# A change to a kernel

A Trainium2 kernel in Tile for eight cores. Each change is traced through the code before it is run; then its result is given, and at the end why.

## The inputs

From the reference program:

~~~python
D_MODEL = 1024
BATCH = 1
SEQ = 1024
DEPTH = 1
HEAD_DIM = 64
N_ATTN_HEADS = 8
ATTN_WIDTH = N_ATTN_HEADS * HEAD_DIM
LRU_WIDTH = D_MODEL - ATTN_WIDTH
N_LRU_BLOCKS = 8
LRU_BLOCK = LRU_WIDTH // N_LRU_BLOCKS
MIX_WIDTH = ATTN_WIDTH + LRU_WIDTH
IN_WIDTH = 3 * ATTN_WIDTH + 2 * LRU_WIDTH
CONV_WIDTH = 4
LRU_C = 8.0
D_FF = 4 * D_MODEL
BLOCK_Q = 128
EPS = 1e-6
kernel_name = 'hymba_style_rglru_stickbreaking_block'
_drawn_inputs = setup_float32
def setup_float32(seed: int = 0) -> dict:
    key = jax.random.key(0)
    ks = jax.random.split(key, 17)
    f32 = jnp.float32
    nrm = lambda kk, shape, s: jax.random.normal(kk, shape, f32) * s
    a0 = jax.random.uniform(ks[10], (DEPTH, LRU_WIDTH), f32, minval=0.9, maxval=0.999)
    return {
        'x': jax.random.normal(ks[0], (BATCH, SEQ, D_MODEL), f32),
        'norm1_g': 1.0 + nrm(ks[1], (DEPTH, D_MODEL), 0.02),
        'w_in': nrm(ks[2], (DEPTH, D_MODEL, IN_WIDTH), D_MODEL ** -0.5),
        'conv_w': nrm(ks[3], (DEPTH, CONV_WIDTH, LRU_WIDTH), CONV_WIDTH ** -0.5),
        'conv_b': nrm(ks[4], (DEPTH, LRU_WIDTH), 0.01),
        'w_rg': nrm(ks[5], (DEPTH, N_LRU_BLOCKS, LRU_BLOCK, LRU_BLOCK), LRU_BLOCK ** -0.5),
        'b_rg': nrm(ks[6], (DEPTH, LRU_WIDTH), 0.01),
        'w_ig': nrm(ks[7], (DEPTH, N_LRU_BLOCKS, LRU_BLOCK, LRU_BLOCK), LRU_BLOCK ** -0.5),
        'b_ig': nrm(ks[8], (DEPTH, LRU_WIDTH), 0.01),
        'lru_lambda': jnp.log(a0) - jnp.log1p(-a0),
        'q_norm_g': 1.0 + nrm(ks[11], (DEPTH, HEAD_DIM), 0.02),
        'k_norm_g': 1.0 + nrm(ks[12], (DEPTH, HEAD_DIM), 0.02),
        'w_out': nrm(ks[13], (DEPTH, MIX_WIDTH, D_MODEL), MIX_WIDTH ** -0.5),
        'norm2_g': 1.0 + nrm(ks[14], (DEPTH, D_MODEL), 0.02),
        'w_up': nrm(ks[15], (DEPTH, D_MODEL, D_FF), D_MODEL ** -0.5),
        'w_down': nrm(ks[16], (DEPTH, D_FF, D_MODEL), D_FF ** -0.5),
    }
def setup_float32(seed=0):
    import zlib
    import numpy as np
    out = dict(_drawn_inputs(seed))
    spreads = {}
    factors = {'norm1_g': 4.154,
     'conv_b': 5.414,
     'b_rg': 33.672,
     'b_ig': 31.594,
     'q_norm_g': 8.0,
     'k_norm_g': 8.0,
     'norm2_g': 9.248}
    for name, (base, spread) in spreads.items():
        noise = np.random.default_rng([zlib.crc32(name.encode()), seed]).standard_normal(out[name].shape)
        drawn = base * np.exp(spread * noise) if base else spread * noise
        out[name] = __import__('jax').numpy.asarray(drawn.astype(out[name].dtype))
    for name, factor in factors.items():
        out[name] = (out[name] * factor).astype(out[name].dtype)
    return out
def setup_inputs():
    return {k: jnp.asarray(v).astype(jnp.bfloat16) for k, v in setup_float32(0).items()}
~~~

## The kernel

This version passes the check below. Lines that stand in the diff are not repeated here, as marked.

~~~python
from contextlib import ExitStack
import concourse.bass as bass
import concourse.tile as tile
from concourse import mybir
F32 = mybir.dt.float32
BF16 = mybir.dt.bfloat16
ALU = mybir.AluOpType
ACT = mybir.ActivationFunctionType
AX = mybir.AxisListType
_N_CORES = 8
EPS = 1e-6
ALL = ("core_a", "core_b", "hbm")
def input_shard_spec():
    return {
        "conv_w": (None, None, ALL),
        "conv_b": (None, ALL),
        "b_rg": (None, ALL),
        "b_ig": (None, ALL),
        "lru_lambda": (None, ALL),
        "w_rg": (None, ALL, None, None),
        "w_ig": (None, ALL, None, None),
        "w_up": (None, None, "hbm"),
        "w_down": (None, "hbm", None),
    }
def rev(ap):
    a = [list(d) for d in ap.ap]
    step, num = a[-1]
    a[-1] = [-step, num]
    return bass.AP(tensor=ap.tensor, offset=ap.offset + step * (num - 1), ap=a)
def kernel(tc, ins, outs):
    nc = tc.nc
    out = outs[0][0]
    x = ins["x"][0]
    w_in = ins["w_in"][0]
    w_out = ins["w_out"][0]
    w_up = ins["w_up"][0]
    w_down = ins["w_down"][0]
    V, S, G, T, Y = nc.vector, nc.scalar, nc.gpsimd, nc.tensor, nc.sync
    with ExitStack() as es:
        cst = es.enter_context(tc.sbuf_pool(name="cst", bufs=1))
        l1 = es.enter_context(tc.sbuf_pool(name="l1", bufs=1))
        wk = es.enter_context(tc.sbuf_pool(name="wk", bufs=2))
# ... lines 43 to 79 stand in the diff
        lnb = cst.tile([128, 1], F32, name="lnb")
        V.memset(lnb[:], 1e-18)
        Ib = []
        for b in range(2):
# ... lines 84 to 99 stand in the diff
        dg = cst.tile([128, 128], BF16, name="dg")
        V.tensor_scalar(out=dg[:], in0=ident[:], scalar1=ss[:, 3:4], scalar2=None, op0=ALU.mult)
        hown = l1.tile([128, 2, 8, 64], BF16, tag="h2", name="hown")
# ... lines 103 to 178 stand in the diff
            V.tensor_reduce(out=st[:, 0, :], in_=sq[:].rearrange("p a (j b) -> p (a j) b", j=2), axis=AX.X, op=ALU.add)
# ... lines 180 to 185 stand in the diff
            for a in range(2):
# ... lines 187 to 196 stand in the diff
                z = ps.tile([128, 512], F32, tag="z", name=f"z{i}_{k0}")
                last = k0 + m == n
                T.matmul(z[:, 0:m], lhsT=qT[:, i * 128:(i + 1) * 128], rhs=kT[:, k0:k0 + m], start=True, stop=not last)
# ... lines 200 to 326 stand in the diff
~~~

## The check

Each version is built for the chip and then run in the instruction-level simulator with its race detector on. The run must end, and the outputs must be finite and agree with the reference within bounds. A version can fail by a data race, a semaphore race, a deadlock, NaN or inf, wrong values, a read of memory that it has not written, or a refusal by the build. The simulator fills memory that was never written with NaN and refuses most reads of bytes that still belong to an earlier tile. Tile gives a tile its slot at its first write; tiles of one tag take their slots in the order in which the code first writes them, while other ready work may be reordered; a deadlock over slots is found when the kernel is built.

## Change 1, to the kernel above

~~~diff
--- before.py
+++ after.py
@@ -43,37 +43,21 @@
         sm = es.enter_context(tc.sbuf_pool(name="sm", bufs=2))
         ps = es.enter_context(tc.psum_pool(name="ps", bufs=2))
         pid_y = Y.partition_id()
-        pid_s = S.partition_id()
-        xown = l1.tile([128, 1024], BF16, tag="x2b", name="xown")
-        for c in range(2):
-            Y.dma_start(out=xown[c * 64:(c + 1) * 64, :], in_=x[bass.ds(pid_y * 64 + c * 512, 64), :])
-        win = cst.tile([128, 8, 5, 64], BF16, name="win")
-        w_in_v = w_in.rearrange("(k p) c -> p k c", p=128)
-        for j in (3, 4, 0, 1, 2):
-            S.dma_start(out=win[:, :, j, :], in_=w_in_v[:, :, bass.ds(pid_s * 64 + j * 512, 64)])
-        prow = cst.tile([26, 128], BF16, name="prow")
-        Y.dma_start(out=prow[0:8, :], in_=ins["norm1_g"][0].rearrange("(r c) -> r c", c=128))
-        def dup(ap):
-            r = ap.shape[0]
-            return ap.unsqueeze(1).to_broadcast([r, 2, 64])
-        def prd(a, b):
-            return prow[a:b, :].rearrange("r (h c) -> r h c", h=2)
-        Y.dma_start(out=prd(16, 20), in_=dup(ins["conv_w"][0]))
-        for r, nm in ((20, "conv_b"), (21, "b_rg"), (22, "b_ig"), (23, "lru_lambda"), (24, "q_norm_g"), (25, "k_norm_g")):
-            Y.dma_start(out=prd(r, r + 1), in_=dup(ins[nm][:, :]))
-        Y.dma_start(out=prow[8:16, :], in_=ins["norm2_g"][0].rearrange("(r c) -> r c", c=128))
-        wrg = cst.tile([128, 128], BF16, name="wrg")
-        wig = cst.tile([128, 128], BF16, name="wig")
-        V.memset(wrg[:], 0.0)
-        V.memset(wig[:], 0.0)
-        for t, nm in ((wrg, "w_rg"), (wig, "w_ig")):
-            for h in range(2):
-                Y.dma_start(out=t[h * 64:(h + 1) * 64, h * 64:(h + 1) * 64], in_=ins[nm][0, 0])
+        es.enter_context(tc.manual_schedule())
+        S.preload_act_table_set("sigmoid_and_others")
+        hT = [cst.tile([128, 8, 8, 64], BF16, name=f"hT{c}") for c in range(2)]
+        mixr = [cst.tile([128, 8, 128], BF16, name=f"mixr{c}") for c in range(2)]
+        res = [[hT[c][:].rearrange("p r k t -> p r (k t)"), cst.tile([128, 8, 512], BF16, name=f"res{c}")[:]] for c in range(2)]
+        shared = [t[:] for t in hT + mixr] + [res[0][1], res[1][1]]
+        cc = es.enter_context(tc.collective(replica_groups=[list(range(8))], shared_outs=shared, sems=8))
+        sems = list(cc.sems)
+        wz = l1.tile([128, 512], BF16, tag="fin", name="wz")
+        V.memset(wz[:], 0.0)
         ident = cst.tile([128, 128], BF16, name="ident")
         mask = cst.tile([128, 128], BF16, name="mask")
         G.memset(ident[:], 1.0)
+        G.memset(mask[:], 0.0)
         G.affine_select(out=ident[:], in_=ident[:], pattern=[[-1, 128]], compare_op=ALU.is_equal, fill=0.0, base=0, channel_multiplier=1)
-        G.memset(mask[:], 0.0)
         G.affine_select(out=mask[:], in_=mask[:], pattern=[[-1, 128]], compare_op=ALU.is_gt, fill=-1e30, base=0, channel_multiplier=1)
         mhalf = cst.tile([128, 4], F32, name="mhalf")
         V.memset(mhalf[:], -0.5)
@@ -84,16 +68,43 @@
             t = cst.tile([128, 1025], F32, name=f"I{b}")
             V.memset(t[:, 1024:1025], 1.0)
             Ib.append(t)
-        hT = [cst.tile([128, 8, 8, 64], BF16, name=f"hT{c}") for c in range(2)]
-        mixr = [cst.tile([128, 8, 128], BF16, name=f"mixr{c}") for c in range(2)]
-        res = [[hT[c][:].rearrange("p r k t -> p r (k t)"), cst.tile([128, 8, 512], BF16, name=f"res{c}")[:]] for c in range(2)]
-        shared = [t[:] for t in hT + mixr] + [res[0][1], res[1][1]]
-        cc = es.enter_context(tc.collective(replica_groups=[list(range(8))], shared_outs=shared, sems=8))
-        sems = list(cc.sems)
+        X = [cst.tile([128, 259], BF16, name=f"X{c}") for c in range(2)]
+        V.memset(X[0][64:128, 0:3], 0.0)
+        wrg = cst.tile([128, 128], BF16, name="wrg")
+        wig = cst.tile([128, 128], BF16, name="wig")
+        V.memset(wrg[:], 0.0)
+        V.memset(wig[:], 0.0)
+        xown = l1.tile([128, 1024], BF16, tag="x2b", name="xown")
+        for c in range(2):
+            Y.dma_start(out=xown[c * 64:(c + 1) * 64, :], in_=x[bass.ds(pid_y * 64 + c * 512, 64), :])
+        prow1 = cst.tile([8, 128], BF16, name="prow1")
+        Y.dma_start(out=prow1[:], in_=ins["norm1_g"][0].rearrange("(r c) -> r c", c=128))
+        win = cst.tile([128, 8, 5, 64], BF16, name="win")
+        w_in_v = w_in.rearrange("(k p) c -> p k c", p=128)
+        for j in (3, 4, 0, 1, 2):
+            Y.dma_start(out=win[:, :, j, :], in_=w_in_v[:, :, bass.ds(pid_y * 64 + j * 512, 64)])
+        def dup(ap):
+            r = ap.shape[0]
+            return ap.unsqueeze(1).to_broadcast([r, 2, 64])
+        prow = cst.tile([18, 128], BF16, name="prow")
+        def prd(a, b):
+            return prow[a:b, :].rearrange("r (h c) -> r h c", h=2)
+        for r, nm in ((12, "conv_b"), (13, "b_rg"), (14, "b_ig"), (15, "lru_lambda"), (16, "q_norm_g"), (17, "k_norm_g")):
+            G.dma_start(out=prd(r, r + 1), in_=dup(ins[nm][:, :]))
+        Y.dma_start(out=prd(8, 12), in_=dup(ins["conv_w"][0]))
+        Y.dma_start(out=prow[0:8, :], in_=ins["norm2_g"][0].rearrange("(r c) -> r c", c=128))
+        for t, nm in ((wrg, "w_rg"), (wig, "w_ig")):
+            for h in range(2):
+                Y.dma_start(out=t[h * 64:(h + 1) * 64, h * 64:(h + 1) * 64], in_=ins[nm][0, 0])
+        def warm(n, nm):
+            t = ps.tile([128, 512], F32, tag="z", name=nm)
+            for _ in range(n):
+                T.matmul(t[:], lhsT=wz[:, 0:128], rhs=wz[:], start=True, stop=True)
+        warm(8, "warm0")
         ss = cst.tile([128, 4], F32, name="ss")
-        jk = cst.tile([128, 1024], BF16, name="jk")
-        S.activation(jk[:, 0:512], xown[:, 0:512], ACT.Square, accum_out=ss[:, 0:1])
-        V.scalar_tensor_tensor(out=jk[:, 512:1024], in0=xown[:, 512:1024], scalar=1.0, in1=xown[:, 512:1024], op0=ALU.mult, op1=ALU.mult, accum_out=ss[:, 1:2])
+        jk = [sm.tile([128, 512], BF16, tag="sq", name=f"jk{b}") for b in range(2)]
+        S.activation(jk[0][:], xown[:, 0:512], ACT.Square, accum_out=ss[:, 0:1])
+        V.scalar_tensor_tensor(out=jk[1][:], in0=xown[:, 512:1024], scalar=1.0, in1=xown[:, 512:1024], op0=ALU.mult, op1=ALU.mult, accum_out=ss[:, 1:2])
         V.tensor_tensor(out=ss[:, 2:3], in0=ss[:, 0:1], in1=ss[:, 1:2], op=ALU.add)
         V.tensor_scalar(out=ss[:, 2:3], in0=ss[:, 2:3], scalar1=1.0 / 1024, scalar2=EPS, op0=ALU.mult, op1=ALU.add)
         G.tensor_tensor(out=ss[:, 3:4], in0=ss[:, 2:3], in1=mhalf[:, 0:1], op=ALU.pow)
@@ -103,76 +114,88 @@
         hps = [ps.tile([128, 4, 2, 64], F32, tag="mm", bufs=3, name=f"hps{b}") for b in range(2)]
         for k in range(8):
             T.matmul(hps[k // 4][:, k % 4].rearrange("p c t -> p (c t)"), lhsT=xown[:, k * 128:(k + 1) * 128], rhs=dg[:], start=True, stop=True)
+        pp1_ps = ps.tile([128, 8], BF16, tag="ms", bufs=1, name="pp1_ps")
+        T.transpose(pp1_ps[:], prow1[:], ident[0:8, 0:8])
+        warm(4, "warm1")
+        pp_ps = ps.tile([128, 18], BF16, tag="ms", bufs=1, name="pp_ps")
+        T.transpose(pp_ps[:], prow[:], ident[0:18, 0:18])
+        warm(8, "warm2")
         for c in range(2):
             V.tensor_copy(out=hown[:, c, 0:4, :], in_=hps[0][:, :, c, :])
             S.copy(hown[:, c, 4:8, :], hps[1][:, :, c, :])
-        for c in range(2):
             inc = cc.remote_dma_broadcast_einops(hT[c][:].rearrange("p r k t -> p r (k t)"), hown[:, c].rearrange("p k t -> p (k t)"), remote_sem=sems[c], repeat="R p f -> S p R f")
             cc.wait_inc(sems[c], inc, acquire=[hT[c][:]])
+        scr = cst.tile([1, 8], BF16, name="scr")
         xo = [cst.tile([128, 1024], BF16, name=f"xo{c}") for c in range(2)]
         wo = cst.tile([128, 8, 1024], BF16, name="wo")
         wu = cst.tile([128, 8, 2048], BF16, name="wu")
         wd = cst.tile([128, 16, 1024], BF16, name="wd")
-        first = hT[0][0:1, 0, 0, 0:1]
-        V.tensor_copy(out=wo[0:1, 0, 0:1], in_=first)
-        V.tensor_copy(out=wo[64:65, 0, 0:1], in_=first)
-        V.tensor_copy(out=wu[0:1, :, 0:1], in_=first.unsqueeze(1).to_broadcast([1, 8, 1]))
-        V.tensor_copy(out=wd[0:1, :, 0:1], in_=first.unsqueeze(1).to_broadcast([1, 16, 1]))
-        for c in range(2):
-            Y.dma_start(out=xo[c][:], in_=x[bass.ds((pid_y // 2) * 128 + c * 512, 128), :])
-        for h in range(2):
-            Y.dma_start(out=wo[h * 64:(h + 1) * 64], in_=w_out[h * 512:(h + 1) * 512, :].rearrange("(k p) d -> p k d", p=64))
-        w_up_v = w_up.rearrange("(k p) f -> p k f", p=128)
-        for k in range(0, 8, 2):
-            Y.dma_start(out=wu[:, k:k + 2, :], in_=w_up_v[:, k:k + 2, :])
-        w_down_v = w_down.rearrange("(m p) d -> p m d", p=128)
-        for m in range(0, 16, 4):
-            Y.dma_start(out=wd[:, m:m + 4], in_=w_down_v[:, m:m + 4])
-        pp_ps = ps.tile([128, 26], BF16, tag="ms", bufs=1, name="pp_ps")
-        T.transpose(pp_ps[:], prow[:], ident[0:26, 0:26])
-        pp = cst.tile([128, 26], F32, name="pp")
+        def load_wu(n):
+            Y.dma_start(out=wu[:, :, n * 512:(n + 1) * 512], in_=w_up.rearrange("(k p) f -> p k f", p=128)[:, :, n * 512:(n + 1) * 512])
+        def load_wd(hf, q):
+            Y.dma_start(out=wd[:, 8 * q:8 * q + 8, hf * 512:(hf + 1) * 512], in_=w_down.rearrange("(m p) d -> p m d", p=128)[:, 8 * q:8 * q + 8, hf * 512:(hf + 1) * 512])
+        def late_weights():
+            Y.dma_start(out=scr[0:1, 1:2], in_=mixr[0][0:1, 0, 0:1])
+            for n in range(1, 4):
+                load_wu(n)
+            for hf in range(2):
+                for q in range(2):
+                    load_wd(hf, q)
+        pp1 = cst.tile([128, 8], F32, name="pp1")
+        V.tensor_copy(out=pp1[:], in_=pp1_ps[:])
+        for k in range(8):
+            V.tensor_scalar(out=win[:, k], in0=win[:, k], scalar1=pp1[:, k:k + 1], scalar2=None, op0=ALU.mult)
+        pp = cst.tile([128, 18], F32, name="pp")
         V.tensor_copy(out=pp[:], in_=pp_ps[:])
-        for k in range(8):
-            V.tensor_scalar(out=win[:, k], in0=win[:, k], scalar1=pp[:, k:k + 1], scalar2=None, op0=ALU.mult)
         gqk = cst.tile([128, 1], F32, name="gqk")
-        V.tensor_tensor(out=gqk[:], in0=pp[:, 24:25], in1=pp[:, 25:26], op=ALU.mult)
+        V.tensor_tensor(out=gqk[:], in0=pp[:, 16:17], in1=pp[:, 17:18], op=ALU.mult)
+        bh = cst.tile([128, 2], F32, name="bh")
+        V.tensor_scalar(out=bh[:], in0=pp[:, 13:15], scalar1=0.5, scalar2=None, op0=ALU.mult)
+        dcv = cst.tile([128, 4, 128], BF16, name="dcv")
+        for k in range(4):
+            V.tensor_scalar(out=dcv[:, k, :], in0=ident[:], scalar1=pp[:, 8 + k:9 + k], scalar2=None, op0=ALU.mult)
         sp2 = cst.tile([128, 1], F32, name="sp2")
-        S.activation(sp2[:], pp[:, 23:24], ACT.Softplus, scale=-1.0)
+        S.activation(sp2[:], pp[:, 15:16], ACT.Softplus, scale=-1.0)
+        S.preload_act_table_set("sigmoid_and_others")
         V.tensor_scalar(out=sp2[:], in0=sp2[:], scalar1=2.0, scalar2=None, op0=ALU.mult)
         nsp4 = cst.tile([128, 1], F32, name="nsp4")
         V.tensor_scalar(out=nsp4[:], in0=sp2[:], scalar1=-2.0, scalar2=None, op0=ALU.mult)
-        bh = cst.tile([128, 2], F32, name="bh")
-        V.tensor_scalar(out=bh[:], in0=pp[:, 21:23], scalar1=0.5, scalar2=None, op0=ALU.mult)
-        dcv = cst.tile([128, 4, 128], BF16, name="dcv")
-        for k in range(4):
-            V.tensor_scalar(out=dcv[:, k, :], in0=ident[:], scalar1=pp[:, 16 + k:17 + k], scalar2=None, op0=ALU.mult)
         vt = cst.tile([128, 8, 64], BF16, name="vt")
         qT = cst.tile([64, 1024], BF16, name="qT")
         kT = cst.tile([64, 1024], BF16, name="kT")
         mix = [cst.tile([128, 4, 2, 128], BF16, name=f"mix{c}") for c in range(2)]
-        X = [cst.tile([128, 259], BF16, name=f"X{c}") for c in range(2)]
-        V.memset(X[0][64:128, 0:3], 0.0)
         gls = [cst.tile([128, 256], BF16, name=f"gl{c}") for c in range(2)]
-        def proj_xg(c):
+        carry = cst.tile([128, 4], F32, name="carry")
+        live = {}
+        def hr(c):
+            for h in range(2):
+                t = wk.tile([128, 8, 4, 64], BF16, tag="hr", name=f"hr{c}{h}")
+                V.tensor_copy(out=t[:], in_=hT[c][:, 4 * h:4 * h + 4].rearrange("p r k t -> p k r t"))
+                live["hr", c, h] = t
+        def xg_mm(c):
             xg = ps.tile([128, 512], F32, tag="mm", bufs=3, name=f"xg{c}")
             for k in range(8):
                 T.matmul(xg[:], lhsT=win[:, k, 3:5, :].rearrange("p j c -> p (j c)"), rhs=hT[c][:, :, k, :], start=(k == 0), stop=(k == 7))
-            Xc = X[c]
-            V.tensor_copy(out=Xc[0:64, 3:259], in_=xg[0:64, 256:512])
+            live["xg", c] = xg
+        def xg_ev(c):
+            Xc, xg = X[c], live["xg", c]
+            V.tensor_copy(out=Xc[0:64, 0:259], in_=xg[0:64, 253:512])
             S.copy(Xc[64:128, 3:259], xg[0:64, 0:256])
-            V.tensor_copy(out=Xc[0:64, 0:3], in_=xg[0:64, 253:256])
             if c == 0:
                 V.tensor_copy(out=X[1][64:128, 0:3], in_=xg[0:64, 509:512])
             S.copy(gls[c][0:64, :], xg[64:128, 256:512])
-            V.tensor_copy(out=gls[c][64:128, :], in_=xg[64:128, 0:256])
-        def proj(c, h):
+            S.copy(gls[c][64:128, :], xg[64:128, 0:256])
+        def qkv_mm(c, h):
             i = 4 * c + 2 * h
-            hr = wk.tile([128, 8, 4, 64], BF16, tag="hr", name=f"hr{i}")
-            V.tensor_copy(out=hr[:], in_=hT[c][:, 4 * h:4 * h + 4].rearrange("p r k t -> p k r t"))
+            t = live["hr", c, h]
             pj = ps.tile([128, 2, 256], F32, tag="mm", bufs=3, name=f"pj{i}")
             for a in range(2):
                 for k in range(8):
-                    T.matmul(pj[:, a, 0:192], lhsT=hr[:, k, 2 * a:2 * a + 2, :].rearrange("p r t -> p (r t)"), rhs=win[:, k, 0:3, :].rearrange("p j c -> p (j c)"), start=(k == 0), stop=(k == 7))
+                    T.matmul(pj[:, a, 0:192], lhsT=t[:, k, 2 * a:2 * a + 2, :].rearrange("p r t -> p (r t)"), rhs=win[:, k, 0:3, :].rearrange("p j c -> p (j c)"), start=(k == 0), stop=(k == 7))
+            live["pj", c, h] = pj
+        def qkv_sq(c, h):
+            i = 4 * c + 2 * h
+            pj = live["pj", c, h]
             sq = sm.tile([128, 2, 128], F32, tag="sq", name=f"sq{i}")
             S.activation(sq[:], pj[:, :, 0:128], ACT.Square)
             st = sm.tile([128, 2, 4], F32, tag="st", name=f"st{i}")
@@ -180,6 +203,10 @@
             V.tensor_scalar(out=st[:, 0, :], in0=st[:, 0, :], scalar1=64.0 * EPS, scalar2=None, op0=ALU.add)
             G.tensor_tensor(out=st[:, 1, :], in0=st[:, 0, :], in1=mhalf[:], op=ALU.pow)
             S.copy(vt[:, i:i + 2, :], pj[:, :, 128:192])
+            live["st", c, h] = st
+        def qk_n(c, h):
+            i = 4 * c + 2 * h
+            pj, st = live["pj", c, h], live["st", c, h]
             qk = sm.tile([128, 2, 2, 64], BF16, tag="qk", name=f"qk{i}")
             V.tensor_tensor(out=qk[:], in0=pj[:, :, 0:128].rearrange("p a (j b) -> p a j b", j=2), in1=st[:, 1, :].rearrange("p (a j) -> p a j", a=2).unsqueeze(3).to_broadcast([128, 2, 2, 64]), op=ALU.mult)
             qkT = ps.tile([128, 2, 128], BF16, tag="ms", bufs=1, name=f"qkT{i}")
@@ -187,10 +214,8 @@
                 T.transpose(qkT[:, a, :], qk[:, a].rearrange("p j b -> p (j b)"), ident[:])
             V.tensor_scalar(out=qT[:, i * 128:(i + 2) * 128], in0=qkT[0:64].rearrange("p a t -> p (a t)"), scalar1=gqk[0:64, :], scalar2=None, op0=ALU.mult)
             S.copy(kT[:, i * 128:(i + 2) * 128], qkT[64:128].rearrange("p a t -> p (a t)"))
-        def attn(i):
-            c = i // 4
+        def Z(i):
             n = (i + 1) * 128
-            o = 1024 - n
             s = wk.tile([128, 1024], F32, tag="s", name=f"s{i}")
             for k0 in range(0, n, 512):
                 m = min(512, n - k0)
@@ -200,127 +225,260 @@
                 if last:
                     T.matmul(z[:, m - 128:m], lhsT=ident[:], rhs=mask[:], start=False, stop=True)
                 S.activation(s[:, k0:k0 + m], z[:, 0:m], ACT.Sigmoid, scale=-8.0)
+            live["s", i] = s
+        def SC(i):
+            n = (i + 1) * 128
+            o = 1024 - n
             I = Ib[i % 2]
-            sr = rev(s[:, 0:n])
+            sr = rev(live["s", i][:, 0:n])
             V.tensor_tensor_scan(out=rev(I[:, o:1024]), data0=sr, data1=sr, initial=1.0, op0=ALU.mult, op1=ALU.min)
             w = wk.tile([128, 1024], BF16, tag="w", name=f"w{i}")
             G.tensor_tensor(out=w[:, 0:n], in0=I[:, o + 1:1025], in1=I[:, o:1024], op=ALU.subtract)
+            live["w", i] = w
+        def W(i, eng=None):
+            w = live["w", i]
             tp = ps.tile([128, 8, 128], BF16, tag="tp", name=f"wtp{i}")
             for k in range(i + 1):
                 T.transpose(tp[:, k, :], w[:, k * 128:(k + 1) * 128], ident[:])
             wT = wk.tile([128, 8, 128], BF16, tag="wT", name=f"wT{i}")
-            if i % 2 == 0:
+            if eng is V:
+                V.tensor_copy(out=wT[:, 0:i + 1], in_=tp[:, 0:i + 1])
+            else:
                 S.copy(wT[:, 0:i + 1], tp[:, 0:i + 1])
-            else:
-                V.tensor_copy(out=wT[:, 0:i + 1], in_=tp[:, 0:i + 1])
+            live["wT", i] = wT
+        def PV(i):
+            c, wT = i // 4, live["wT", i]
             po = ps.tile([64, 128], F32, tag="ms", bufs=1, name=f"po{i}")
             for k in range(i + 1):
                 T.matmul(po[:], lhsT=vt[:, k, :], rhs=wT[:, k, :], start=(k == 0), stop=(k == i))
             S.copy(mix[c][0:64, i % 4, :, :], po[:].unsqueeze(1).to_broadcast([64, 2, 128]))
-        carry = cst.tile([128, 4], F32, name="carry")
-        def lru(c):
+        def lt(nm, c, dt=F32):
+            t = l1.tile([128, 256], dt, tag=nm, name=f"{nm}{c}")
+            live[nm, c] = t
+            return t
+        def lru_u(c):
             gl, Xc = gls[c][:], X[c]
             u_ps = ps.tile([128, 256], F32, tag="mm", bufs=3, name=f"u_ps{c}")
             for k in range(4):
                 T.matmul(u_ps[:], lhsT=dcv[:, k, :], rhs=Xc[:, k:k + 256], start=(k == 0), stop=(k == 3))
-            u = l1.tile([128, 256], BF16, tag="u", name=f"u{c}")
-            S.activation(u[:], u_ps[:], ACT.Identity, bias=pp[:, 20:21])
+            u = lt("u", c, BF16)
+            S.activation(u[:], u_ps[:], ACT.Identity, bias=pp[:, 12:13])
+            g2 = lt("g2", c)
+            S.activation(g2[:], gl, ACT.Square, scale=0.044715 ** 0.5)
+            V.scalar_tensor_tensor(out=g2[:], in0=g2[:], scalar=1.0, in1=gl, op0=ALU.add, op1=ALU.mult)
+        def lru_g(c):
+            u = live["u", c]
             ri = ps.tile([128, 2, 256], F32, tag="mm", bufs=3, name=f"ri{c}")
             T.matmul(ri[:, 0, :], lhsT=wrg[:], rhs=u[:], start=True, stop=True)
             T.matmul(ri[:, 1, :], lhsT=wig[:], rhs=u[:], start=True, stop=True)
-            tr = l1.tile([128, 256], F32, tag="tr", name=f"tr{c}")
-            ti = l1.tile([128, 256], F32, tag="ti", name=f"ti{c}")
-            S.activation(tr[:], ri[:, 0, :], ACT.Tanh, bias=bh[:, 0:1], scale=0.5)
-            S.activation(ti[:], ri[:, 1, :], ACT.Tanh, bias=bh[:, 1:2], scale=0.5)
-            th = l1.tile([128, 256], F32, tag="th", name=f"th{c}")
-            S.activation(th[:], tr[:], ACT.Tanh, bias=sp2[:], scale=sp2[:])
-            l1t = l1.tile([128, 256], F32, tag="l1t", name=f"l1t{c}")
-            l2t = l1.tile([128, 256], F32, tag="l2t", name=f"l2t{c}")
+            S.activation(lt("tr", c)[:], ri[:, 0, :], ACT.Tanh, bias=bh[:, 0:1], scale=0.5)
+            S.activation(lt("ti", c)[:], ri[:, 1, :], ACT.Tanh, bias=bh[:, 1:2], scale=0.5)
+        def lru_t(c):
+            gl = gls[c][:]
+            S.activation(lt("th", c)[:], live["tr", c][:], ACT.Tanh, bias=sp2[:], scale=sp2[:])
+            tg = lt("tg", c)
+            S.activation(tg[:], live["g2", c][:], ACT.Tanh, scale=(2.0 / 3.141592653589793) ** 0.5)
+        def lru_v(c):
+            tg, b = live["tg", c], lt("b", c)
+            V.scalar_tensor_tensor(out=b[:], in0=live["ti", c][:], scalar=1.0, in1=live["u", c][:], op0=ALU.add, op1=ALU.mult)
+            V.scalar_tensor_tensor(out=tg[:], in0=tg[:], scalar=1.0, in1=gls[c][:], op0=ALU.add, op1=ALU.mult)
+        def lru_e(c):
+            th, l1t, l2t, a, sq = live["th", c], lt("l1t", c), lt("l2t", c), lt("a", c), lt("sqt", c)
+            S.preload_act_table_set("natural_log_exp_and_others")
             S.activation(l1t[:], th[:], ACT.Ln, bias=lnb[:])
             S.activation(l2t[:], th[:], ACT.Ln, bias=1.0)
             V.scalar_tensor_tensor(out=l1t[:], in0=l1t[:], scalar=0.5, in1=l2t[:], op0=ALU.mult, op1=ALU.subtract)
-            sq = l1.tile([128, 256], F32, tag="sqt", name=f"sqt{c}")
-            a = l1.tile([128, 256], F32, tag="a", name=f"a{c}")
-            S.activation(sq[:], l1t[:], ACT.Exp)
-            S.activation(a[:], tr[:], ACT.Exp, scale=nsp4[:], bias=nsp4[:])
-            b = l1.tile([128, 256], F32, tag="b", name=f"b{c}")
-            V.scalar_tensor_tensor(out=b[:], in0=ti[:], scalar=1.0, in1=u[:], op0=ALU.add, op1=ALU.mult)
-            V.tensor_tensor(out=b[:], in0=b[:], in1=sq[:], op=ALU.mult)
-            g2 = l1.tile([128, 256], F32, tag="g2", name=f"g2{c}")
-            S.activation(g2[:], gl, ACT.Square, scale=0.044715 ** 0.5)
-            V.scalar_tensor_tensor(out=g2[:], in0=g2[:], scalar=1.0, in1=gl, op0=ALU.add, op1=ALU.mult)
-            tg = l1.tile([128, 256], F32, tag="tg", name=f"tg{c}")
-            S.activation(tg[:], g2[:], ACT.Tanh, scale=(2.0 / 3.141592653589793) ** 0.5)
-            V.scalar_tensor_tensor(out=tg[:], in0=tg[:], scalar=1.0, in1=gl, op0=ALU.add, op1=ALU.mult)
-            h = l1.tile([128, 256], F32, tag="h", name=f"h{c}")
+            S.activation(a[:], live["tr", c][:], ACT.Exp, scale=nsp4[:], bias=nsp4[:])
+        def lru_f(c):
+            S.activation(live["sqt", c][:], live["l1t", c][:], ACT.Exp)
+            S.preload_act_table_set("sigmoid_and_others")
+        def lru_h(c):
+            a, b, sq, tg = live["a", c], live["b", c], live["sqt", c], live["tg", c]
+            V.scalar_tensor_tensor(out=b[:], in0=b[:], scalar=0.5, in1=sq[:], op0=ALU.mult, op1=ALU.mult)
+            h = lt("h", c)
             init = 0.0 if c == 0 else carry[64:128, 1:2]
             V.tensor_tensor_scan(out=h[64:128, :], data0=a[64:128, :], data1=b[64:128, :], initial=init, op0=ALU.mult, op1=ALU.add)
             V.tensor_copy(out=carry[0:64, 0:1], in_=h[64:128, 255:256])
-            V.tensor_tensor_scan(out=h[0:64, :], data0=a[0:64, :], data1=b[0:64, :], initial=carry[0:64, 0:1], op0=ALU.mult, op1=ALU.add)
-            if c == 0:
-                V.tensor_copy(out=carry[64:128, 1:2], in_=h[0:64, 255:256])
             for q in range(2):
-                p0 = 64 * (1 - q)
-                sl = slice(p0, p0 + 64)
+                sl = slice(64 * (1 - q), 64 * (1 - q) + 64)
+                if q == 1:
+                    V.tensor_tensor_scan(out=h[sl, :], data0=a[sl, :], data1=b[sl, :], initial=carry[0:64, 0:1], op0=ALU.mult, op1=ALU.add)
+                    if c == 0:
+                        V.tensor_copy(out=carry[64:128, 1:2], in_=h[0:64, 255:256])
                 for e in range(2):
-                    V.scalar_tensor_tensor(out=mix[c][64:128, 2 * q:2 * q + 2, e, :], in0=h[sl, :].rearrange("p (a b) -> p a b", a=2), scalar=0.5, in1=tg[sl, :].rearrange("p (a b) -> p a b", a=2), op0=ALU.mult, op1=ALU.mult)
+                    (G if q == 0 else V).tensor_tensor(out=mix[c][64:128, 2 * q:2 * q + 2, e, :], in0=h[sl, :].rearrange("p (a b) -> p a b", a=2), in1=tg[sl, :].rearrange("p (a b) -> p a b", a=2), op=ALU.mult)
         def a2a(c):
             inc = cc.remote_dma_broadcast_einops(mixr[c][:], mix[c][:].rearrange("p a b t -> p (a b t)"), remote_sem=sems[2 + c], rearrange="R p (S t) -> S p R t")
             cc.wait_inc(sems[2 + c], inc, acquire=[mixr[c][:]])
-        def mlp(c):
-            mr = mixr[c]
-            x2 = l1.tile([128, 1024], F32, tag="x2", name=f"x2{c}")
-            x2b = l1.tile([128, 1024], BF16, tag="x2b", name=f"x2b{c}")
-            h2 = l1.tile([128, 8, 128], BF16, tag="h2", name=f"h2{c}")
-            s2 = sm.tile([128, 4], F32, tag="s2", name=f"s2{c}")
-            tp = ps.tile([128, 8, 128], BF16, tag="tp", name=f"htp{c}")
-            for hf in range(2):
-                y = ps.tile([128, 512], F32, tag="mm", bufs=3, name=f"y{c}{hf}")
-                sl = slice(hf * 512, hf * 512 + 512)
-                T.matmul(y[:], lhsT=ident[:], rhs=xo[c][:, sl], start=True, stop=False)
+        def y_mm(c, hf):
+            y = ps.tile([128, 512], F32, tag="mm", bufs=3, name=f"y{c}{hf}")
+            sl = slice(hf * 512, hf * 512 + 512)
+            T.matmul(y[:], lhsT=ident[:], rhs=xo[c][:, sl], start=True, stop=False)
+            for k in range(8):
+                T.matmul(y[:], lhsT=mixr[c][:, k, :], rhs=wo[:, k, sl], start=False, stop=(k == 7))
+            if hf == 0:
+                live["x2", c] = l1.tile([128, 1024], F32, tag="x2", name=f"x2{c}")
+                live["x2b", c] = l1.tile([128, 1024], BF16, tag="x2b", name=f"x2b{c}")
+                live["h2", c] = l1.tile([128, 8, 128], BF16, tag="h2", name=f"h2{c}")
+                live["s2", c] = sm.tile([128, 4], F32, tag="s2", name=f"s2{c}")
+            S.copy(live["x2b", c][:, sl], y[:])
+            S.mul(live["x2", c][:, sl], y[:], 0.5)
+        def y_sq(c, hf):
+            sl = slice(hf * 512, hf * 512 + 512)
+            jk = sm.tile([128, 512], BF16, tag="sq", name=f"jk{c}{hf}")
+            S.activation(jk[:], live["x2", c][:, sl], ACT.Square, scale=2.0, accum_out=live["s2", c][:, hf:hf + 1])
+        def y_t(c, hf):
+            if hf == 0:
+                live["htp", c] = ps.tile([128, 8, 128], BF16, tag="tp", name=f"htp{c}")
+            tp, x2b, h2 = live["htp", c], live["x2b", c], live["h2", c]
+            for k in range(4 * hf, 4 * hf + 4):
+                T.transpose(tp[:, k, :], x2b[:, k * 128:(k + 1) * 128], ident[:])
+            V.tensor_tensor(out=h2[:, 4 * hf:4 * hf + 4, :], in0=tp[:, 4 * hf:4 * hf + 4, :], in1=pp[:, 4 * hf:4 * hf + 4].unsqueeze(2).to_broadcast([128, 4, 128]), op=ALU.mult)
+        def up_mm(c, n):
+            h2 = live["h2", c]
+            if n == 0:
+                live["actT", c] = l1.tile([128, 16, 128], BF16, tag="actT", name=f"actT{c}")
+            up = ps.tile([128, 4, 128], F32, tag="mm", bufs=3, name=f"up{c}{n}")
+            for j in range(4):
+                m = 4 * n + j
                 for k in range(8):
-                    T.matmul(y[:], lhsT=mr[:, k, :], rhs=wo[:, k, sl], start=False, stop=(k == 7))
-                V.tensor_copy(out=x2b[:, sl], in_=y[:])
-                S.mul(x2[:, sl], y[:], 0.5)
-                S.activation(jk[:, sl], y[:], ACT.Square, accum_out=s2[:, hf:hf + 1])
-                for k in range(4 * hf, 4 * hf + 4):
-                    T.transpose(tp[:, k, :], x2b[:, k * 128:(k + 1) * 128], ident[:])
-                V.tensor_tensor(out=h2[:, 4 * hf:4 * hf + 4, :], in0=tp[:, 4 * hf:4 * hf + 4, :], in1=pp[:, 8 + 4 * hf:12 + 4 * hf].unsqueeze(2).to_broadcast([128, 4, 128]), op=ALU.mult)
+                    T.matmul(up[:, j, :], lhsT=wu[:, k, m * 128:(m + 1) * 128], rhs=h2[:, k, :], start=(k == 0), stop=(k == 7))
+            live["up", c, n] = up
+        def up_ev(c, n):
+            ru = wk.tile([128, 4, 128], BF16, tag="ru", name=f"ru{c}{n}")
+            S.activation(ru[:], live["up", c, n][:], ACT.Relu)
+            V.tensor_tensor(out=live["actT", c][:, 4 * n:4 * n + 4, :], in0=ru[:], in1=ru[:], op=ALU.mult)
+        def r2_v(c):
+            s2 = live["s2", c]
             r2 = sm.tile([128, 2], F32, tag="r2", name=f"r2{c}")
             V.tensor_tensor(out=r2[:, 0:1], in0=s2[:, 0:1], in1=s2[:, 1:2], op=ALU.add)
             V.tensor_scalar(out=r2[:, 0:1], in0=r2[:, 0:1], scalar1=1.0 / 1024, scalar2=EPS, op0=ALU.mult, op1=ALU.add)
             V.reciprocal(out=r2[:, 1:2], in_=r2[:, 0:1])
-            actT = l1.tile([128, 16, 128], BF16, tag="actT", name=f"actT{c}")
-            for n in range(4):
-                up = ps.tile([128, 4, 128], F32, tag="mm", bufs=3, name=f"up{c}{n}")
-                for j in range(4):
-                    m = 4 * n + j
-                    for k in range(8):
-                        T.matmul(up[:, j, :], lhsT=wu[:, k, m * 128:(m + 1) * 128], rhs=h2[:, k, :], start=(k == 0), stop=(k == 7))
-                ru = wk.tile([128, 4, 128], BF16, tag="ru", name=f"ru{c}{n}")
-                S.activation(ru[:], up[:], ACT.Relu)
-                V.tensor_tensor(out=actT[:, 4 * n:4 * n + 4, :], in0=ru[:], in1=ru[:], op=ALU.mult)
-            for hf in range(2):
-                dn = ps.tile([128, 512], F32, tag="mm", bufs=3, name=f"dn{c}{hf}")
-                sl = slice(hf * 512, hf * 512 + 512)
-                for m in range(16):
-                    T.matmul(dn[:], lhsT=actT[:, m, :], rhs=wd[:, m, sl], start=(m == 0), stop=(m == 15))
-                po = wk.tile([128, 512], BF16, tag="po", name=f"pout{c}{hf}")
-                V.scalar_tensor_tensor(out=po[:], in0=dn[:], scalar=r2[:, 1:2], in1=x2[:, sl], op0=ALU.mult, op1=ALU.add)
-                s = sems[4 + 2 * c + hf]
-                inc = cc.remote_dma_broadcast_einops(res[c][hf], po[:], remote_sem=s, repeat="R p f -> S p R f")
-                cc.wait_inc(s, inc, acquire=[res[c][hf]])
-                rv = res[c][hf].rearrange("p (a b) f -> p a b f", b=2)
-                fin = l1.tile([128, 4, 512], BF16, tag="fin", name=f"fin{c}{hf}")
-                V.tensor_tensor(out=fin[:], in0=rv[:, :, 0], in1=rv[:, :, 1], op=ALU.add)
-                Y.dma_start(out=out[c * 512:(c + 1) * 512, sl].rearrange("(a p) f -> p a f", p=128), in_=fin[:])
+            live["r2", c] = r2
+        def dn_mm(c, hf):
+            sl = slice(hf * 512, hf * 512 + 512)
+            dn = ps.tile([128, 512], F32, tag="mm", bufs=3, name=f"dn{c}{hf}")
+            for m in range(16):
+                T.matmul(dn[:], lhsT=live["actT", c][:, m, :], rhs=wd[:, m, sl], start=(m == 0), stop=(m == 15))
+            po = wk.tile([128, 512], BF16, tag="po", name=f"pout{c}{hf}")
+            V.scalar_tensor_tensor(out=po[:], in0=dn[:], scalar=live["r2", c][:, 1:2], in1=live["x2", c][:, sl], op0=ALU.mult, op1=ALU.add)
+            s = sems[4 + 2 * c + hf]
+            inc = cc.remote_dma_broadcast_einops(res[c][hf], po[:], remote_sem=s, repeat="R p f -> S p R f")
+            cc.wait_inc(s, inc, acquire=[res[c][hf]])
+        def fin(c, hf):
+            sl = slice(hf * 512, hf * 512 + 512)
+            rv = res[c][hf].rearrange("p (a b) f -> p a b f", b=2)
+            f = l1.tile([128, 4, 512], BF16, tag="fin", name=f"fin{c}{hf}")
+            V.tensor_tensor(out=f[:], in0=rv[:, :, 0], in1=rv[:, :, 1], op=ALU.add)
+            Y.dma_start(out=out[c * 512:(c + 1) * 512, sl].rearrange("(a p) f -> p a f", p=128), in_=f[:])
+        hr(0)
+        Y.dma_start(out=scr[0:1, 0:1], in_=live["hr", 0, 0][0:1, 0, 0, 0:1])
         for c in range(2):
-            proj_xg(c)
-            for h in range(2):
-                proj(c, h)
-            lru(c)
-            for i in range(4 * c, 4 * c + 4):
-                attn(i)
-            a2a(c)
-        for c in range(2):
-            mlp(c)
+            Y.dma_start(out=xo[c][:], in_=x[bass.ds((pid_y // 2) * 128 + c * 512, 128), :])
+        for h in range(2):
+            Y.dma_start(out=wo[h * 64:(h + 1) * 64], in_=w_out[h * 512:(h + 1) * 512, :].rearrange("(k p) d -> p k d", p=64))
+        load_wu(0)
+        xg_mm(0)
+        qkv_mm(0, 0)
+        xg_ev(0)
+        qkv_mm(0, 1)
+        qkv_sq(0, 0)
+        lru_u(0)
+        qkv_sq(0, 1)
+        hr(1)
+        xg_mm(1)
+        qk_n(0, 0)
+        lru_g(0)
+        Z(0)
+        Z(1)
+        qk_n(0, 1)
+        SC(0)
+        SC(1)
+        lru_t(0)
+        W(0)
+        Z(2)
+        Z(3)
+        lru_v(0)
+        SC(2)
+        SC(3)
+        W(1)
+        lru_e(0)
+        PV(0)
+        PV(1)
+        lru_f(0)
+        qkv_mm(1, 0)
+        W(2)
+        PV(2)
+        xg_ev(1)
+        W(3)
+        lru_h(0)
+        PV(3)
+        a2a(0)
+        late_weights()
+        qkv_sq(1, 0)
+        qkv_mm(1, 1)
+        lru_u(1)
+        qk_n(1, 0)
+        lru_g(1)
+        qkv_sq(1, 1)
+        Z(4)
+        lru_t(1)
+        qk_n(1, 1)
+        SC(4)
+        Z(5)
+        lru_v(1)
+        lru_e(1)
+        lru_f(1)
+        y_mm(0, 0)
+        y_mm(0, 1)
+        y_t(0, 0)
+        SC(5)
+        y_t(0, 1)
+        y_sq(0, 0)
+        y_sq(0, 1)
+        lru_h(1)
+        up_mm(0, 0)
+        Z(6)
+        W(4)
+        up_ev(0, 0)
+        SC(6)
+        up_mm(0, 1)
+        W(5)
+        PV(4)
+        Z(7)
+        up_ev(0, 1)
+        SC(7)
+        up_mm(0, 2)
+        PV(5)
+        W(6)
+        up_ev(0, 2)
+        up_mm(0, 3)
+        PV(6)
+        W(7)
+        up_ev(0, 3)
+        r2_v(0)
+        PV(7)
+        a2a(1)
+        dn_mm(0, 0)
+        dn_mm(0, 1)
+        y_mm(1, 0)
+        y_mm(1, 1)
+        y_t(1, 0)
+        y_t(1, 1)
+        y_sq(1, 0)
+        y_sq(1, 1)
+        up_mm(1, 0)
+        up_ev(1, 0)
+        fin(0, 0)
+        up_mm(1, 1)
+        up_ev(1, 1)
+        fin(0, 1)
+        up_mm(1, 2)
+        up_ev(1, 2)
+        up_mm(1, 3)
+        up_ev(1, 3)
+        r2_v(1)
+        dn_mm(1, 0)
+        dn_mm(1, 1)
+        fin(1, 0)
+        fin(1, 1)
~~~

### Trace

1. Hunks in order.
 - Hunk 1: `manual_schedule`, a table preload and the collective move to the front. `wz` is new (l1 tag "fin"). The `xown`, `win`, `prow` and `wrg` loads leave this hunk, and `mask`'s memset moves up.
 - Hunk 2: the loads return. `win` goes on Y, `prow1` [8,128] splits off, and `prow` becomes [18,128] with six rows loaded on G. `warm` writes PSUM tag "z". `jk` moves to sm tag "sq".
 - Hunk 3: two tiles of tag "ms" (`pp1_ps`, `pp_ps`), the sends inside the `hown` loop, `scr`, split weight loads, new `pp` columns, and `hr`, `xg_mm`, `xg_ev`, `qkv_mm`, `qkv_sq`.
 - Hunks 4 and 5: `qk_n` and `Z` split off.
 - Hunk 6: `SC`, `W`, `PV`, the `lru_*` pieces, the MLP pieces, and a hand-written interleave.

2. Do the `pp` columns match their rows? `prow[0:8]` is norm2, `prd(8, 12)` is conv_w, and rows 12 to 17 are conv_b, b_rg, b_ig, lambda, q and k. The readers are `8 + k:9 + k` for `dcv`, `12:13` for the `u` bias, `13:15` for `bh`, `15:16` for `sp2`, `16:17` times `17:18` for `gqk`, and `4 * hf:4 * hf + 4` for norm2. All 18 rows are written before the transpose, and `ident[0:18, 0:18]` fits. The transposes output 18 and 8 bf16 elements, both even and step 1, so every pair of 2-byte slots is an aligned word, as the Trainium skill's PSUM page wants.

3. PSUM banks: mm 3, z 2, ms 1, tp 2, total 8. `warm` tiles [128,512] F32 take one bank each. `wz` is memset whole before `lhsT=wz[:, 0:128]`, and nothing reads the results. Three warm tiles rotate over the two z slots on one engine.

4. Can "ms" lock? `pp_ps` is first written before the line `V.tensor_copy(out=pp1[:], in_=pp1_ps[:])`. With one slot, TensorE waits for that copy. Ahead of it on V stand the `hown` copies, which need only `hps` (earlier on TensorE). The wait therefore leads back to completed TensorE work, with no cycle between the engine queues. Afterwards `qkT0`, `qkT2`, `po0`, ... each have their reader in code before the next writer.

5. Tag "mm", three slots: hps0, hps1, xg0, then pj00, pj01, u_ps0, then xg1. `xg_mm(1)` comes before `qk_n(0, 0)`, which holds the last read of pj00. V runs `hr(1)` and then the `qk` multiply; they need hT[1] and `st` from G, neither of which needs a TensorE instruction after xg1. The remaining triples go the same way: ri0 takes pj00's slot, freed by the V multiply of `qk_n(0, 0)`, which needs no transpose issued after ri0. pj10 finds ri0's or pj01's slot freed, the latter by the V multiply of `qk_n(0, 1)`, and pj11 follows `xg_ev(1)`. Later y00, y01, up00 to up03, dn00 and dn01 each have their evacuation queued first or independent of the next matmul.

6. Tag "w", two slots: `SC(3)` writes w3 while w1's reader `W(1)` comes later in code. G waits; TensorE runs `W(0)`, `Z(2)`, `Z(3)`, `W(1)`. The Z matmuls need z slots freed by S sigmoids, whose `s2` and `s3` slots were freed by the scans of `SC(0)` and `SC(1)`. `W(1)` needs w1 and tp slot 2. None of these needs w3. At `SC(6)` w4 has been read by `W(4)`, and at `SC(7)` w5 by `W(5)`. Tag "wT" always has PV of i-2 before W of i.

7. The bufs=1 l1 tags: `tr1` at `lru_g(1)` follows `lru_e(0)`'s `a`; `b1` and `tg1` follow `lru_h(0)`; `x21` at `y_mm(1, 0)` follows both `dn_mm(0, ...)`; `actT1` follows them too. `x2b0` takes xown's bytes and h2 takes hown's, long after their readers. `fin` takes `wz` after the last warm. The `live` keys do not collide: "sqt", "l1t", "st" and "s" stay distinct, and each is stored before it is fetched.

8. Is the RG-LRU algebra unchanged? Formerly 0.5 stood in the mix product. Now `scalar=0.5` scales `b` before the scan. The recurrence is linear from 0.0 and the carry holds the same halved h, so h*tg equals the old 0.5*h*tg. `g2` still precedes `lru_t`. The G product for q=0 reads h and tg at partitions 64 to 127, all in SBUF, which G may access.

9. `Xc[0:64, 0:259]` from `xg[0:64, 253:512]` is 259 columns: 3 of history and 256 of data, equal to the two old copies. `X[0][64:128, 0:3]` is memset, and `X[1][64:128, 0:3]` comes from xg0 columns 509 to 511, before `lru_u(1)`.

10. Norm 2: `x2` holds 0.5*y, and Square with `scale=2.0` gives y squared. Both `y_sq` halves precede `r2_v`.

11. Weights: `load_wu(0)` covers columns 0 to 511, which `up_mm(c, 0)` reads as m=0..3; `late_weights` loads n=1..3. Four `load_wd` calls cover m 0 to 15 by both halves, all coded before `up_mm(0, 1)` and `dn_mm(0, 0)`. The gate on `mixr[0]` holds Y, yet `a2a(0)` is issued earlier on every core, and no core's `a2a(0)` needs `late_weights`.

12. Could a peer's `po` land in hT[0] while it is still read, since `res[0][0]` aliases it? A core sends `po` only after `y_mm(0, ...)` acquired `mixr[0]` from all eight cores. Each core's mix[0] derives from xg0 and, through `PV(3)` and `qkv`, from both `hr` copies; those are all the hT[0] readers. hT[1] is ordered likewise by mixr[1]. Each of the eight semaphores carries one exchange, so no other increment meets a wait.

13. Activation tables: Sigmoid and Tanh share the preloaded set. Ln and Exp run between the `natural_log_exp_and_others` preload in `lru_e` and the return in `lru_f`, with only PV copies between. The Trainium skill's ScalarE page counts copy among the functions that every set carries. Softplus is outside; that page says the back end puts a load before each activation that needs one.

14. Space: the old `jk` (2048 bytes) leaves; `prow1` (256) and `scr` (32 padded) come. The "sq" tag stays at 1024 bytes, since [128,512] bf16 equals [128,2,128] F32. The total shrinks.

15. No fault is found. The riskiest accesses are the slot waits whose freeing read stands later in the code (`pp_ps`, w3). The pp1 copy and `W(1)` close them, each on a queue independent of the waiter. The residual doubt is how the builder treats those waits under `manual_schedule`. The forecast is a pass.

Verdict before the run: it passes the check (chance of passing: 73 in 100).

### Result

The version passed the check.

## Why change 1 passed

A near version failed with a data race:

~~~text
concourse.bass_interp.WorkerRaceCondition: Worker process crashed during simulation: 2 (exit code 1), 3 (exit code 1), 4 (exit code 1), 5 (exit code 1), 6 (exit code 1)
Worker 2 raised bass_rust.RaceCondition: Multi-core race on hT0_114: prior op issued by core 1, current op issued by core 0 (detected on core 1)
WRITE(hT0_114) without proper synchronization with prior op READ(hT0_114) that updates DMAHW6_88 to 32, but this WRITE only waited on DMAHW6_88 >= 16. The prior op is SDMA packets on HWDGE queue of SP (qSPDynamicHW) engines 0 (#14 on engine 0).
[cut]
~~~

From that version to this one:

~~~diff
--- before.py
+++ after.py
@@ -135,10 +135,4 @@
         def load_wd(hf, q):
             Y.dma_start(out=wd[:, 8 * q:8 * q + 8, hf * 512:(hf + 1) * 512], in_=w_down.rearrange("(m p) d -> p m d", p=128)[:, 8 * q:8 * q + 8, hf * 512:(hf + 1) * 512])
-        Y.dma_start(out=scr[0:1, 0:1], in_=hT[0][0:1, 0, 0, 0:1])
-        for c in range(2):
-            Y.dma_start(out=xo[c][:], in_=x[bass.ds((pid_y // 2) * 128 + c * 512, 128), :])
-        for h in range(2):
-            Y.dma_start(out=wo[h * 64:(h + 1) * 64], in_=w_out[h * 512:(h + 1) * 512, :].rearrange("(k p) d -> p k d", p=64))
-        load_wu(0)
         def late_weights():
             Y.dma_start(out=scr[0:1, 1:2], in_=mixr[0][0:1, 0, 0:1])
@@ -379,4 +373,10 @@
             Y.dma_start(out=out[c * 512:(c + 1) * 512, sl].rearrange("(a p) f -> p a f", p=128), in_=f[:])
         hr(0)
+        Y.dma_start(out=scr[0:1, 0:1], in_=live["hr", 0, 0][0:1, 0, 0, 0:1])
+        for c in range(2):
+            Y.dma_start(out=xo[c][:], in_=x[bass.ds((pid_y // 2) * 128 + c * 512, 128), :])
+        for h in range(2):
+            Y.dma_start(out=wo[h * 64:(h + 1) * 64], in_=w_out[h * 512:(h + 1) * 512, :].rearrange("(k p) d -> p k d", p=64))
+        load_wu(0)
         xg_mm(0)
         qkv_mm(0, 0)
~~~

The risky spot is the aliasing of `res[0][0]` onto `hT[0]`: `dn_mm(0, 0)` on each core pushes `po` into every peer's hT0 bytes, so all peer reads of hT0 must be finished by then. A local wait by itself does not hold back a peer's write. Here the order travels through data that a peer sends, `mixr[0]`.

In the printed version the readers of hT[0] are the `hr(0)` copies and the `xg_mm(0)` matmuls. Both feed `mix[0]`, which `a2a(0)` pushes into every core's `mixr[0]`. `cc.wait_inc` only declares that count; the reads of `mixr[0]` in `y_mm(0, ...)` wait for it, so no core can form `po` before the pushes of all eight cores have landed. The gate DMA reads `live["hr", 0, 0][0:1, 0, 0, 0:1]`, a local copy, so it leaves no read of hT0.

In the near version that DMA read `hT[0][0:1, 0, 0, 0:1]` into `scr`. Nothing that a core sends depends on `scr`, so a peer's write was unordered with it. The message names the pair: a WRITE of hT0_114 issued by core 0 against a READ on the SP queue by core 1, which takes DMAHW6_88 to 32 while the writer had waited only for 16. The writer is the `res[0][0]` push: only it and the earlier `hown` push write those bytes remotely, and the gate's read, covered by `acquire=[hT[c][:]]`, waits until the `hown` pushes have landed. The rule comes from the code and the message.

On a chip. No chip run of this version is shown, and a pass in the simulator leaves that open.

The trace in hindsight. The forecast was right. Step 12 decided it: it asked whether a peer's `po` could land in hT[0] while still read, and traced the readers through `mixr[0]`. Its claim "those are all the hT[0] readers" holds only because the gate reads the `hr` copy; the step does not mention that DMA, which is where the near version broke. Step 15 ranked local slot waits as riskiest, and the pass settles its doubt about `manual_schedule`. Steps 6 and 13 stopped at the printed lines and needed nothing left out.

To carry over. When a buffer that peers write remotely is reused, list every local reader, gate DMAs included, and check that each one is ordered before the send of the data whose arrival lets the peer send the overwrite, as the readers here are by feeding that data.
